# A change to a kernel

A Trainium2 kernel in Tile. Each change is traced through the code before it is run; then its result is given, and at the end why.

## The inputs

From the reference program:

~~~python
D_MODEL = 1024
BATCH = 1
SEQ = 1024
DEPTH = 1
CHUNK = 64
D_MIX = D_MODEL
SSD_WIDTH = D_MIX // 2
ATTN_WIDTH = D_MIX - SSD_WIDTH
SSD_HEAD_DIM = 64
SSD_HEADS = SSD_WIDTH // SSD_HEAD_DIM
SSD_GROUPS = 2
SSD_HPG = SSD_HEADS // SSD_GROUPS
SSD_STATE = 128
SSD_CONV = 4
SSD_CHUNK = CHUNK
XBC_DIM = SSD_WIDTH + 2 * SSD_GROUPS * SSD_STATE
ATTN_HEAD_DIM = 64
ATTN_HEADS = ATTN_WIDTH // ATTN_HEAD_DIM
LEFT_CHUNKS = 8
BAND = (LEFT_CHUNKS + 1) * CHUNK
MAX_REL = 128
N_REL = 2 * MAX_REL + 1
FFN_DIM = 2816
FFN_CONV = 3
ADA_DIM = 6 * D_MODEL
IN_SIZES = (SSD_WIDTH, XBC_DIM, SSD_HEADS, ATTN_WIDTH, ATTN_WIDTH, ATTN_WIDTH)
IN_DIM = sum(IN_SIZES)
IN_SPLITS = [int(v) for v in np.cumsum(IN_SIZES)[:-1]]
EPS = 1e-6
kernel_name = "hymba_ssd_chunkattn_convffn_adaln"
_drawn_inputs = setup_inputs
def setup_inputs(seed: int = 0) -> dict:
    key = jax.random.key(seed)
    ks = jax.random.split(key, 24)
    f32 = jnp.float32
    nrm = lambda k, shape, sc: jax.random.normal(k, shape, f32) * sc
    u = jax.random.uniform(ks[10], (DEPTH, SSD_HEADS), f32)
    dt0 = jnp.exp(u * (jnp.log(0.1) - jnp.log(0.001)) + jnp.log(0.001))
    return {
        "x": nrm(ks[0], (BATCH, SEQ, D_MODEL), 1.0),
        "c": nrm(ks[1], (BATCH, D_MODEL), 1.0),
        "norm_mix_w": 1.0 + nrm(ks[2], (DEPTH, D_MODEL), 0.05),
        "w_ada": nrm(ks[3], (DEPTH, D_MODEL, ADA_DIM), 0.02),
        "b_ada": nrm(ks[4], (DEPTH, ADA_DIM), 0.02),
        "w_in": nrm(ks[5], (DEPTH, D_MODEL, IN_DIM), D_MODEL ** -0.5),
        "ssd_conv_w": nrm(ks[6], (DEPTH, SSD_CONV, XBC_DIM), SSD_CONV ** -0.5),
        "ssd_conv_b": nrm(ks[7], (DEPTH, XBC_DIM), 0.02),
        "dt_bias": dt0 + jnp.log(-jnp.expm1(-dt0)),
        "a_log": jnp.log(jax.random.uniform(ks[8], (DEPTH, SSD_HEADS), f32, 1.0, 16.0)),
        "d_skip": 1.0 + nrm(ks[9], (DEPTH, SSD_HEADS), 0.1),
        "ssd_norm_w": 1.0 + nrm(ks[11], (DEPTH, SSD_WIDTH), 0.05),
        "rel_bias": nrm(ks[12], (DEPTH, ATTN_HEADS, N_REL), 0.5),
        "w_out": nrm(ks[13], (DEPTH, D_MIX, D_MODEL), D_MIX ** -0.5),
        "norm_ffn_w": 1.0 + nrm(ks[14], (DEPTH, D_MODEL), 0.05),
        "w_up": nrm(ks[15], (DEPTH, D_MODEL, 2 * FFN_DIM), D_MODEL ** -0.5),
        "ffn_conv_w": nrm(ks[16], (DEPTH, FFN_CONV, 2 * FFN_DIM), FFN_CONV ** -0.5),
        "w_down": nrm(ks[17], (DEPTH, FFN_DIM, D_MODEL), FFN_DIM ** -0.5),
        "final_norm_w": 1.0 + nrm(ks[18], (D_MODEL,), 0.05),
    }
def setup_inputs(seed=0):
    import zlib
    import numpy as np
    out = dict(_drawn_inputs(seed))
    spreads = {}
    factors = {'norm_mix_w': 3.016,
     'ssd_conv_b': 7.607,
     'd_skip': 27.256,
     'ssd_norm_w': 4.061,
     'rel_bias': 3.727,
     'norm_ffn_w': 2.862}
    for name, (base, spread) in spreads.items():
        noise = np.random.default_rng([zlib.crc32(name.encode()), seed]).standard_normal(out[name].shape)
        drawn = base * np.exp(spread * noise) if base else spread * noise
        out[name] = __import__('jax').numpy.asarray(drawn.astype(out[name].dtype))
    for name, factor in factors.items():
        out[name] = (out[name] * factor).astype(out[name].dtype)
    return out
~~~

## The kernel

This version passes the check below.

~~~python
from contextlib import ExitStack
import numpy as np
import concourse.bass as bass
import concourse.tile as tile
from concourse import mybir
from concourse.masks import make_identity
from concourse._compat import with_exitstack
F32 = mybir.dt.float32
F32R = mybir.dt.float32r
AF = mybir.ActivationFunctionType
ALU = mybir.AluOpType
PSUM = bass.MemoryType.PSUM
P = 128
D = 1024
S = 1024
KT = D // P
NT = S // P
H = 512
FFN = 2816
NF = FFN // P
EPS = 1e-6
WZB, ROWST, ROWST2, DTST, WOST = 5, 0, 1, 2, 3
PB = (2, 2, 1, 3)
FOLD = (0, 1, 0, 1)
UB = 4
MB1, MB2 = 1, 1
GP, GPL = {}, (0,1,2)
XL = (3, 4, 5, 6)
GROUPS = [4, 4, 4, 4, 3, 3]
B_ADA, NMIX, NFFN, SNW, SCW, SCB, FCW, DTB, ALOG, DSK = (
    0, 48, 56, 64, 68, 100, 108, 240, 248, 256)
NPK = 264
SH_M, SC_M, G_M, SH_F, SC_F, G_F = (8 * i for i in range(6))
def f32(ap):
    return ap.bitcast(F32)
@with_exitstack
def tile_block(ctx: ExitStack, tc: tile.TileContext, x, crep, pk, w_ada, w_first, w_ft, w_z,
               w_out, w_up, w_down, bias, fnw, out, dbg=None):
    nc = tc.nc
    V, A, G, T = nc.vector, nc.scalar, nc.gpsimd, nc.tensor
    def dump(name, ap):
        if dbg and name in dbg:
            nc.sync.dma_start(dbg[name], ap)
    def mm3(ps, lh, ll, rh, rl, start, stop):
        T.matmul(ps, lh, rh, start=start, stop=False)
        T.matmul(ps, lh, rl, start=False, stop=False)
        T.matmul(ps, ll, rh, start=False, stop=stop)
    def split(hi, lo, src, ehi, elo, scale=None):
        if scale is not None:
            A.activation(hi, src, AF.Copy, scale=scale)
            V.scalar_tensor_tensor(lo, src, scale, f32(hi), op0=ALU.mult, op1=ALU.subtract)
            return
        if ehi is A:
            A.activation(hi, src, AF.Copy)
        else:
            ehi.tensor_copy(hi, src)
        elo.tensor_tensor(lo, src, f32(hi), ALU.subtract)
    const = ctx.enter_context(tc.tile_pool(name="const", bufs=1))
    raw = ctx.enter_context(tc.tile_pool(name="raw", bufs=2))
    wu = ctx.enter_context(tc.tile_pool(name="wu", bufs=2))
    pkt = const.tile([P, NPK], F32, name="pkt")
    rowa = const.tile([P, D], F32, name="rowa")
    rowb = const.tile([P, D], F32, name="rowb")
    ident = const.tile([P, P], F32, name="ident")
    mhalf = const.tile([P, 8], F32, name="mhalf")
    modc = const.tile([P, 48], F32, name="modc")
    st1 = const.tile([P, 64], F32, name="st1")
    stc = [0]
    def stat(n=1):
        if stc[0] + n > 64:
            stc[0] = 0
        a = st1[:, stc[0]:stc[0] + n]
        stc[0] += n
        return a
    def rstd(ms, eps=EPS):
        n = ms.shape[-1]
        r = stat(n)
        G.tensor_scalar(ms, ms, eps, None, op0=ALU.add)
        G.tensor_tensor(r, ms, mhalf[:, 0:n], ALU.pow)
        return r
    nc.sync.dma_start(rowa, crep)
    nc.sync.dma_start(pkt, pk)
    make_identity(nc, ident)
    G.memset(mhalf, -0.5)
    def raw_tile(n=1024):
        return raw.tile([P, 1024], F32, tag="raw", name="raw_t")[:, 0:n]
    def mod_col(ft, t):
        nc.sync.dma_start(t, w_ada[ft])
        V.tensor_tensor_reduce(out=t, in0=t, in1=rowa, scale=1.0, scalar=0.0,
                               op0=ALU.mult, op1=ALU.add, accum_out=modc[:, ft:ft + 1])
    def row_of(cols, dst, psp, tag, bufs, tmp):
        for hh in range(2):
            t = tmp()
            ps = psp.tile([P, 512], F32, tag=tag, bufs=bufs, name="rowps")
            V.tensor_tensor(t.rearrange("p (a b) -> p a b", a=4),
                            ident.unsqueeze(1).to_broadcast([P, 4, P]),
                            cols[:, 4 * hh:4 * hh + 4].unsqueeze(2).to_broadcast([P, 4, P]), ALU.mult)
            T.matmul(ps, ones, t, start=True, stop=True)
            A.activation(dst[:, hh * 512:(hh + 1) * 512], ps, AF.Copy)
    def wu_pair(src, hieng, loeng, pool=None):
        t = raw_tile()
        nc.sync.dma_start(t, src)
        wh = (pool or wu).tile([P, 1024], F32R, tag="wh", name="wh")
        wl = (pool or wu).tile([P, 1024], F32R, tag="wl", name="wl")
        split(wh, wl, t, hieng, loeng)
        return wh, wl
    es_ht = ExitStack()
    htp = es_ht.enter_context(tc.tile_pool(name="htp", bufs=1, side="left"))
    hth = htp.tile([P, KT, S], F32R, name="hth")
    htl = htp.tile([P, KT, S], F32R, name="htl")
    hts_h = [hth[:, :, 0:512], hth[:, :, 512:1024]]
    hts_l = [htl[:, :, 0:512], htl[:, :, 512:1024]]
    es_y = ExitStack()
    yp = es_y.enter_context(tc.tile_pool(name="yp", bufs=1, side="right"))
    es_at = ExitStack()
    qkp = es_at.enter_context(tc.tile_pool(name="qkp", bufs=8, side="right"))
    vp = es_at.enter_context(tc.tile_pool(name="vp", bufs=2, side="right"))
    es_0 = ExitStack()
    s0 = es_0.enter_context(tc.tile_pool(name="s0", bufs=1, side="right"))
    ps0 = es_0.enter_context(tc.tile_pool(name="ps0", bufs=1, space=PSUM))
    def qk_tile(dt):
        return qkp.tile([P, 1024], dt, tag="qk", name="qk")
    V.tensor_scalar(rowb, rowa, 0.5, None, op0=ALU.mult)
    A.activation(rowa, rowb, AF.Tanh)
    V.scalar_tensor_tensor(rowa, rowa, 1.0, rowb, op0=ALU.add, op1=ALU.mult)
    amix = const.tile([P, 8], F32, name="amix")
    bmix = const.tile([P, 8], F32, name="bmix")
    affn = const.tile([P, 8], F32, name="affn")
    bffn = const.tile([P, 8], F32, name="bffn")
    def mod_scale(dst, sc, nw, kt):
        t = stat()
        V.tensor_tensor(t, modc[:, sc + kt:sc + kt + 1], pkt[:, B_ADA + sc + kt:B_ADA + sc + kt + 1],
                        ALU.add)
        V.scalar_tensor_tensor(dst[:, kt:kt + 1], t, 1.0, pkt[:, nw + kt:nw + kt + 1],
                               op0=ALU.add, op1=ALU.mult)
    def mod_shift(dst, sh, kt):
        V.tensor_tensor(dst[:, kt:kt + 1], modc[:, sh + kt:sh + kt + 1],
                        pkt[:, B_ADA + sh + kt:B_ADA + sh + kt + 1], ALU.add)
    V.tensor_scalar(pkt[:, SCW:FCW], pkt[:, SCW:FCW], 0.5, None, op0=ALU.mult)
    V.tensor_scalar(pkt[:, SNW:SCW], pkt[:, SNW:SCW], 512.0 ** 0.5, None, op0=ALU.mult)
    gw = pkt[:, FCW:DTB].rearrange("p (i s j) -> p i s j", s=2, j=3)[:, :, 0, :]
    V.tensor_scalar(gw, gw, 0.5, None, op0=ALU.mult)
    qk = {}
    def new_pair(p):
        qk[p] = dict(qh=qk_tile(F32R), ql=qk_tile(F32R), kh=qk_tile(F32R), kl=qk_tile(F32R),
                     v=vp.tile([P, NT, 2, 2, 64], F32R, tag="v", name="v"))
    def evac_qkv(p, which, hh, ps, tmp, tps):
        d = qk[p]
        c = slice(hh * 512, hh * 512 + 512)
        if which == 0:
            split(d["qh"][:, c], d["ql"][:, c], ps, A, V, scale=0.125)
        elif which == 1:
            split(d["kh"][:, c], d["kl"][:, c], ps, A, V)
        else:
            A.activation(tmp, ps, AF.Copy)
            for j in range(4):
                T.transpose(tps[:, j * P:(j + 1) * P], tmp[:, j * P:(j + 1) * P], ident)
            b = slice(4 * hh, 4 * hh + 4)
            tv = tps.rearrange("p (a h b) -> p a h b", a=4, h=2)
            split(d["v"][:, b, :, 0, :], d["v"][:, b, :, 1, :], tv, A, V)
    def norm_to(xt, dst, ms):
        A.activation(dst, xt, AF.Square, scale=1.0 / 32.0, accum_out=ms)
    def h_block(tps, a, b, kt, hh, hi, lo, tmp):
        c = slice(hh * 512, hh * 512 + 512) if hi.shape[-1] == S else slice(0, 512)
        A.activation(tmp, tps, AF.Identity, scale=a[:, kt:kt + 1], bias=b[:, kt:kt + 1])
        V.tensor_copy(hi[:, kt, c], tmp)
        V.tensor_tensor(lo[:, kt, c], tmp, f32(hi[:, kt, c]), ALU.subtract)
    wsh = s0.tile([P, KT, 768], F32R, name="wsh")
    wsl = yp.tile([P, 4096], F32R, tag="y", name="wsl")[:, 0:5 * 768].rearrange(
        "p (a b) -> p a b", a=5)
    wsl2 = s0.tile([P, 3, 768], F32R, name="wsl2")
    def ws_lo(kt):
        return wsl[:, kt, :] if kt < 5 else wsl2[:, kt - 5, :]
    xts = []
    for st in range(NT):
        xts.append(qk_tile(F32))
    for p in (0, 1):
        new_pair(p)
    for st in range(4):
        nc.sync.dma_start(xts[st], x[st * P:(st + 1) * P, :])
    def norm1(st):
        ms = stat()
        junk = s0.tile([P, D], F32, tag="junk", name="junk")
        norm_to(xts[st], junk, ms)
        r = rstd(ms)
        V.tensor_scalar(xts[st], xts[st], r, None, op0=ALU.mult)
    for st in range(4):
        norm1(st)
    for hh in range(2):
        accs = [ps0.tile([P, 512], F32, tag="acc0", bufs=6, name="acc0") for _ in range(6)]
        for kt in range(KT):
            if hh == 0:
                mod_col(SC_M + kt, wu.tile([P, 1024], F32, tag="wh", name="adat"))
                mod_scale(amix, SC_M, NMIX, kt)
                mod_col(SH_M + kt, wu.tile([P, 1024], F32, tag="wl", name="adat2"))
                mod_shift(bmix, SH_M, kt)
                t = raw_tile(768)
                nc.sync.dma_start(t, w_first[kt])
                split(wsh[:, kt, :], ws_lo(kt), t, A, V)
                for st in range(4, NT):
                    if XL[st - 4] == kt:
                        V.tensor_copy(xts[st][:, 0:1], amix[:, kt:kt + 1])
                        nc.sync.dma_start(xts[st], x[st * P:(st + 1) * P, :])
                        norm1(st)
            tps = ps0.tile([P, 512], F32, tag="tp0", bufs=2, name="tp0")
            for j in range(4):
                T.transpose(tps[:, j * P:(j + 1) * P], xts[4 * hh + j][:, kt * P:(kt + 1) * P], ident)
            tmp = s0.tile([P, 512], F32, tag="hf", bufs=1, name="hf")
            h_block(tps, amix, bmix, kt, hh, hth, htl, tmp)
            c = slice(hh * 512, hh * 512 + 512)
            for t in range(6):
                w = slice(t * P, (t + 1) * P)
                mm3(accs[t], wsh[:, kt, w], ws_lo(kt)[:, w], hth[:, kt, c], htl[:, kt, c],
                    kt == 0, kt == KT - 1)
        for t in range(6):
            tmp = tps = None
            if t % 3 == 2:
                tmp = s0.tile([P, 512], F32, tag="hf", bufs=1, name="hfv")
                tps = ps0.tile([P, 512], F32, tag="tp0", bufs=2, name="tpv")
            evac_qkv(t // 3, t % 3, hh, accs[t], tmp, tps)
    es_0.close()
    dump("qh", f32(qk[0]["qh"]))
    dump("ql", f32(qk[0]["ql"]))
    dump("hth", f32(hth[:, 0, :]))
    pp = es_at.enter_context(tc.tile_pool(name="pp", bufs=8, side="right", reuse_waits="tile"))
    bp = es_at.enter_context(tc.tile_pool(name="bp", bufs=3, side="right", reuse_waits="tile"))
    ptp = es_at.enter_context(tc.tile_pool(name="ptp", bufs=1, side="right", reuse_waits="tile"))
    es_p1 = ExitStack()
    ps1 = es_p1.enter_context(tc.tile_pool(name="ps1", bufs=1, space=PSUM, reuse_waits="tile"))
    ya = yp.tile([P, NT, 512], F32, tag="y", name="ya")
    pt = ptp.tile([P, 6, 512], F32R, name="pt")
    ptc = [0]
    def s_tile():
        return ps1.tile([P, 1024], F32, tag="s", bufs=2, name="s")
    def p_tile():
        return pp.tile([P, 640], F32, tag="p", name="p")
    def tp_tile():
        return ps1.tile([P, 512], F32, tag="tp", bufs=2, name="tp")
    def attn_scores(p, i, bt):
        d = qk[p]
        j0 = max(0, i - 4)
        n = (i - j0 + 1) * P
        off = (j0 - (i - 4)) * P
        parts = [(0, n)] if n <= 512 else [(0, 320), (320, 320)]
        st = [s_tile(), s_tile()]
        terms = [("qh", "kh"), ("qh", "kl"), ("ql", "kh")]
        for pi, (a, w) in enumerate(parts):
            for ti, (qn, kn) in enumerate(terms):
                for h in range(2):
                    r = slice(64 * h, 64 * h + 64)
                    T.matmul(st[h][:, 512 * pi:512 * pi + w], d[qn][r, i * P:(i + 1) * P],
                             d[kn][r, j0 * P + a:j0 * P + a + w], start=ti == 0, stop=ti == 2)
        res = []
        for h in range(2):
            pt_ = p_tile()
            nm, rs = stat(), stat()
            if len(parts) == 1:
                src, bsl, dst = st[h][:, 0:n], bt[h][:, off:off + n], pt_[:, 0:n]
            else:
                src = st[h].rearrange("p (a b) -> p a b", a=2)[:, :, 0:320]
                bsl = bt[h].rearrange("p (a b) -> p a b", a=2)
                dst = pt_.rearrange("p (a b) -> p a b", a=2)
            V.tensor_tensor_reduce(out=dst, in0=src, in1=bsl, scale=-1.0, scalar=3e38,
                                   op0=ALU.add, op1=ALU.min, accum_out=nm)
            pv_ = pt_[:, 0:n]
            A.activation(pv_, pv_, AF.Exp, scale=-1.0, bias=nm, accum_out=rs)
            rr = stat()
            V.reciprocal(rr, rs)
            V.tensor_scalar(pv_, pv_, rr, None, op0=ALU.mult)
            res.append(pt_)
        return res
    def attn_pv(p, u, h, p0, p1):
        d = qk[p]
        i0, i1 = 2 * u, 2 * u + 1
        lo0, lo1 = max(0, i0 - 4), max(0, i1 - 4)
        blocks = []
        for j in range(lo1, i0 + 1):
            blocks.append((j, 0, 256))
        blocks.append((i1, 128, 128))
        if lo0 < lo1:
            blocks.append((lo0, 0, 128))
        pv = ps1.tile([P, 512], F32, tag="pv", bufs=1, name="pv")[:, 0:256]
        nb = len(blocks)
        done = 0
        while done < nb:
            bank, used = [], 0
            while done + len(bank) < nb and used + blocks[done + len(bank)][2] <= 512:
                b = blocks[done + len(bank)]
                bank.append((b, used))
                used += b[2]
            tps = tp_tile()
            for (j, c0, n), o in bank:
                if c0 == 0:
                    T.transpose(tps[:, o:o + P], p0[:, (j - lo0) * P:(j - lo0 + 1) * P], ident)
                if c0 + n == 256:
                    o1 = o + P - c0
                    T.transpose(tps[:, o1:o1 + P], p1[:, (j - lo1) * P:(j - lo1 + 1) * P], ident)
            k = ptc[0] % 3
            ptc[0] += 1
            hi, lo = pt[:, 2 * k, 0:used], pt[:, 2 * k + 1, 0:used]
            split(hi, lo, tps[:, 0:used], A, V)
            for bi, ((j, c0, n), o) in enumerate(bank):
                g = done + bi
                w = d["v"][:, j, h, :, :].rearrange("p a b -> p (a b)")
                T.matmul(pv[:, c0:c0 + n], w, hi[:, o:o + n], start=g == 0, stop=False)
                T.matmul(pv[:, c0:c0 + n], w, lo[:, o:o + n], start=False, stop=g == nb - 1)
            done += len(bank)
        r = slice(64 * h, 64 * h + 64)
        tl = ptp.tile([64, 256], F32, tag="tl", bufs=2, name="tl")
        A.activation(tl, pv[64:128, :], AF.Copy)
        V.tensor_tensor(ya[r, 2 * u:2 * u + 2, p * P:(p + 1) * P],
                        pv[0:64, :].rearrange("p (a b) -> p a b", a=2),
                        tl.rearrange("p (a b) -> p a b", a=2), ALU.add)
    def attention(p, extra=()):
        extra = dict(extra)
        bt = []
        for h in range(2):
            t = bp.tile([P, 640], F32, tag="bias", name="bias")
            nc.sync.dma_start(t, bias[2 * p + h])
            G.memset(t[0:64, 576:640], -1e30)
            G.memset(t[64:128, 0:64], -1e30)
            bt.append(t)
        for u in range(4):
            pa = attn_scores(p, 2 * u, bt)
            pb = attn_scores(p, 2 * u + 1, bt)
            for fn in extra.get(u, ()):
                fn()
            for h in range(2):
                attn_pv(p, u, h, pa[h], pb[h])
    def gemm_ft(wh, wl, outs, rh, rl):
        for hh in range(2):
            for kt in range(KT):
                w = slice(kt * P, (kt + 1) * P)
                mm3(outs[hh], wh[:, w], wl[:, w], rh[hh][:, kt, :], rl[hh][:, kt, :], kt == 0,
                    kt == KT - 1)
    def gemm_part(p, which):
        if which == 0:
            new_pair(p)
        wh, wl = wu_pair(w_ft[8 + 3 * (p - 2) + which], A, G)
        outs = [ps1.tile([P, 512], F32, tag="acc", bufs=1, name="acc") for _ in range(2)]
        gemm_ft(wh, wl, outs, hts_h, hts_l)
        for hh in range(2):
            tmp = tps = None
            if which == 2:
                tmp, tps = p_tile()[:, 0:512], tp_tile()
            evac_qkv(p, which, hh, outs[hh], tmp, tps)
    def conv_silu(ft, dst, th2):
        wh, wl = wu_pair(w_ft[ft], A, G)
        ps = s_tile()
        gemm_ft(wh, wl, [ps[:, 0:512], ps[:, 512:1024]], hts_h, hts_l)
        w = [pkt[:, SCW + 4 * ft + j:SCW + 4 * ft + j + 1] for j in range(4)]
        A.activation(dst, ps, AF.Identity, scale=w[3], bias=pkt[:, SCB + ft:SCB + ft + 1])
        for j in range(1, 4):
            V.scalar_tensor_tensor(dst[:, j:S], ps[:, 0:S - j], w[3 - j], dst[:, j:S],
                                   op0=ALU.mult, op1=ALU.add)
        for hh in range(2):
            c = slice(hh * 512, hh * 512 + 512)
            th = th2()
            A.activation(th, dst[:, c], AF.Tanh)
            V.scalar_tensor_tensor(dst[:, c], th, 1.0, dst[:, c], op0=ALU.add, op1=ALU.mult)
    part = lambda p, w: (lambda: gemm_part(p, w))
    attention(0)
    for p in (1, 2):
        attention(p, {u: [part(p + 1, w) for w in ws] for u, ws in GP.items()})
        for w in GPL:
            gemm_part(p + 1, w)
    attention(3)
    es_at.close()
    xsp = es_y.enter_context(tc.tile_pool(name="xsp", bufs=1, side="right", reuse_waits="tile"))
    xs = xsp.tile([P, NT, 512], F32, name="xs")
    x1 = (ya, xs)
    es_b = ExitStack()
    bcx = es_b.enter_context(tc.tile_pool(name="bcx", bufs=1, side="right", reuse_waits="tile"))
    bt_ = [bcx.tile([P, S], F32, name=f"bt{g}") for g in range(2)]
    ct_ = [bcx.tile([P, S], F32, name=f"ct{g}") for g in range(2)]
    bcp = es_b.enter_context(tc.tile_pool(name="bcp", bufs=1, side="right", reuse_waits="tile"))
    zs = bcp.tile([P, NT, 520], F32, name="zs")
    sm = {n: bcp.tile([P, 64], F32, name="sm_" + n)
          for n in ("nx", "e", "t", "t2", "p", "dt", "adt")}
    ex3 = bcp.tile([P, 192], F32, name="ex3")
    for i, n in enumerate(("ea", "de", "cd")):
        sm[n] = ex3[:, 64 * i:64 * i + 64]
    tle1 = bcp.tile([P, 2, P], F32, name="tle1")
    tle, ones = tle1[:, 0, :], tle1[:, 1, :]
    sgt = bcp.tile([P, P], F32, name="sgt")
    G.memset(ones, 1.0)
    G.affine_select(out=tle, in_=ones, compare_op=ALU.is_ge, fill=0.0, base=0,
                    pattern=[[1, P]], channel_multiplier=-1)
    G.affine_select(out=sgt, in_=ones, compare_op=ALU.is_gt, fill=0.0, base=0,
                    pattern=[[-1, P]], channel_multiplier=1)
    na = bcp.tile([P, 8], F32, name="na")
    es_t = ExitStack()
    wzp = es_t.enter_context(tc.tile_pool(name="wzp", bufs=1, side="right", reuse_waits="tile"))
    def th512():
        return wzp.tile([P, 512], F32, tag="th", bufs=2, name="th")
    for g in range(2):
        conv_silu(4 + g, bt_[g], th512)
        conv_silu(6 + g, ct_[g], th512)
    for ft in range(4):
        xt = bcp.tile([P, S], F32, tag="rm", bufs=2, name="xst")
        conv_silu(ft, xt, th512)
        for hh in range(2):
            tps = tp_tile()
            for j in range(4):
                T.transpose(tps[:, j * P:(j + 1) * P], xt[:, (4 * hh + j) * P:(4 * hh + j + 1) * P],
                            ident)
            A.activation(xs[:, 4 * hh:4 * hh + 4, ft * P:(ft + 1) * P],
                         tps.rearrange("p (a b) -> p a b", a=4), AF.Copy)
    wop_ = []
    halves = [slice(0, 512), slice(512, 1024)]
    order = [4, 5, 6, 7, 0, 1, 2, 3]
    def wout_weights(dh, js):
        ws = []
        for j in js:
            if dh == 0 and j < 2:
                wh = wu.tile([P, 1024], F32R, tag="wh", name="wh")
                wl = wu.tile([P, 1024], F32R, tag="wl", name="wl")
            else:
                wh = wop_[0].tile([P, 1024], F32R, tag=f"woh{dh}{j}", name="woh")
                wl = wop_[0].tile([P, 1024], F32R, tag=f"wol{dh}{j}", name="wol")
            t = raw_tile()
            for b in range(2):
                nc.sync.dma_start(t[:, b * 512:(b + 1) * 512], w_out[order[2 * j + b], :, halves[dh]])
            tv = t.rearrange("p (a b) -> p a b", a=2)
            (V if FOLD[j] else G).tensor_tensor(
                tv, tv, rowb[:, halves[dh]].unsqueeze(1).to_broadcast([P, 2, 512]), ALU.mult)
            split(wh, wl, t, A, V)
            ws += [(wh[:, 0:512], wl[:, 0:512]), (wh[:, 512:1024], wl[:, 512:1024])]
        return ws
    def wz_weights(ch):
        ws = []
        for a in range(4):
            th_ = wzp.tile([P, 2, 260], F32R, tag="wzh", bufs=WZB, name="wzh")
            tl_ = wzp.tile([P, 2, 260], F32R, tag="wzl", bufs=WZB, name="wzl")
            t = raw_tile(520)
            nc.sync.dma_start(t, w_z[ch, :, a * 520:(a + 1) * 520])
            split(th_, tl_, t.rearrange("p (a b) -> p a b", a=2), A, V, scale=0.5)
            ws.append((th_, tl_))
        return ws
    def z_tile(ch, st, wz):
        if st % 4 < 2:
            ps = ps1.tile([P, 512], F32, tag=("acc", "pv")[st % 4], bufs=1, name="zps")[:, 0:260]
        else:
            ps = s_tile()[:, 0:260]
        c = slice(st * P, (st + 1) * P)
        for kt in range(KT):
            mm3(ps, hth[:, kt, c], htl[:, kt, c], wz[kt // 2][0][:, kt % 2, :],
                wz[kt // 2][1][:, kt % 2, :], kt == 0, kt == KT - 1)
        nz = 260
        th = th512()
        A.activation(th[:, 0:nz], ps[:, 0:nz], AF.Tanh)
        V.scalar_tensor_tensor(zs[:, st, ch * 260:ch * 260 + nz], th[:, 0:nz], 1.0, ps[:, 0:nz],
                               op0=ALU.add, op1=ALU.mult)
        if ch == 1:
            V.scalar_tensor_tensor(zs[:, st, 512:520], ps[:, 252:260], 2.0,
                                   pkt[:, DTB:DTB + 8], op0=ALU.mult, op1=ALU.add)
    def dt_prep():
        dtr = zs[:, :, 512:520]
        c8 = lambda t: t.rearrange("p (c h) -> p c h", c=8)
        V.scalar_tensor_tensor(c8(sm["nx"]), dtr, -1.0, dtr, op0=ALU.mult, op1=ALU.min)
        A.activation(sm["e"], sm["nx"], AF.Exp)
        A.activation(na, pkt[:, ALOG:ALOG + 8], AF.Exp)
        V.tensor_scalar(sm["t"], sm["e"], 2.0, None, op0=ALU.add)
        V.reciprocal(sm["t"], sm["t"])
        V.tensor_tensor(sm["t"], sm["t"], sm["e"], ALU.mult)
        V.tensor_tensor(sm["t2"], sm["t"], sm["t"], ALU.mult)
        V.tensor_scalar(sm["p"], sm["t2"], 1.0 / 15.0, None, op0=ALU.mult)
        for k in range(6, 0, -1):
            V.scalar_tensor_tensor(sm["p"], sm["p"], 1.0 / (2 * k + 1), sm["t2"], op0=ALU.add,
                                   op1=ALU.mult)
        V.scalar_tensor_tensor(sm["p"], sm["p"], 1.0, sm["t"], op0=ALU.add, op1=ALU.mult)
        V.tensor_scalar(c8(sm["t"]), dtr, 0.0, None, op0=ALU.max)
        V.scalar_tensor_tensor(sm["dt"], sm["p"], 2.0, sm["t"], op0=ALU.mult, op1=ALU.add)
        V.scalar_tensor_tensor(sm["adt"].rearrange("p (c h) -> p c h", c=8),
                               sm["dt"].rearrange("p (c h) -> p c h", c=8), -1.0,
                               na.unsqueeze(1).to_broadcast([P, 8, 8]), op0=ALU.mult, op1=ALU.mult)
        dps = tp_tile()
        for i, m in enumerate((tle, sgt, ones)):
            T.matmul(dps[:, 64 * i:64 * i + 64], m, sm["adt"], start=True, stop=True)
        A.activation(ex3, dps[:, 0:192], AF.Exp)
    for kt in range(KT):
        mod_col(G_M + kt, bcp.tile([P, S], F32, tag="rm", bufs=2, name="mt"))
    wz = wz_weights(1)
    for st in range(NT):
        z_tile(1, st, wz)
    wz = wz_weights(0)
    gcol = const.tile([P, 16], F32, name="gcol")
    gbias = [pkt[:, B_ADA + o:B_ADA + o + 8] for o in (G_M, G_F)]
    V.tensor_tensor(gcol[:, 0:8], modc[:, G_M:G_M + 8], pkt[:, B_ADA + G_M:B_ADA + G_M + 8], ALU.add)
    for st in range(NT):
        z_tile(0, st, wz)
        if st == ROWST:
            row_of(gcol[:, 0:8], rowb, ps1, "tp", 2, th512)
        if st == DTST:
            dt_prep()
        if st == WOST:
            ws0 = wout_weights(0, (0, 1))
    es_t.close()
    es_p1.close()
    es_ht.close()
    es_w = ExitStack()
    wop = es_w.enter_context(tc.tile_pool(name="wop", bufs=1, side="left", reuse_waits="tile"))
    wop_.append(wop)
    es_p2b = ExitStack()
    ps2b = es_p2b.enter_context(tc.tile_pool(name="ps2b", bufs=1, space=PSUM, side="left",
                                             reuse_waits="tile"))
    es_p2a = ExitStack()
    ps2a = es_p2a.enter_context(tc.tile_pool(name="ps2a", bufs=1, space=PSUM, side="right",
                                             reuse_waits="tile"))
    sp = es_b.enter_context(tc.tile_pool(name="sp", bufs=1, side="right", reuse_waits="tile"))
    def hb(n, c):
        return sm[n][:, c * 8:c * 8 + 8].unsqueeze(2).to_broadcast([P, 8, 64])
    def h8(ap):
        return ap.rearrange("p (h d) -> p h d", h=8)
    state = [sp.tile([P, 512], F32, name=f"state{i}") for i in range(2)]
    snw_b = pkt[:, SNW:SNW + 4].unsqueeze(2).to_broadcast([P, 4, P])
    def x_tile():
        return ps2b.tile([P, 512], F32, tag="x", bufs=PB[1], name="xps")
    def ssd_tile(name):
        return ps2a.tile([P, 512], F32, tag="ssd", bufs=PB[3], name=name)
    xdts = []
    def ssd_chunk(c):
        cs = slice(c * P, (c + 1) * P)
        prev, cur = state[c % 2], state[(c + 1) % 2]
        rm = bcp.tile([P, S], F32, tag="rm", bufs=2, name="rm").rearrange("p (h l) -> p h l", h=8)
        V.tensor_tensor(rm, tle.unsqueeze(1).to_broadcast([P, 8, P]),
                        sm["adt"][:, c * 8:c * 8 + 8].unsqueeze(2).to_broadcast([P, 8, P]), ALU.mult)
        xdts.append(0)
        xdts[c] = xdt = bcp.tile([P, 512], F32, tag="xdt", bufs=2, name="xdt")
        xdd = bcp.tile([P, 512], F32, tag="xdd", bufs=2, name="xdd")
        V.tensor_tensor(h8(xdt), h8(xs[:, c, :]), hb("dt", c), ALU.mult)
        G.tensor_tensor(h8(xdd), h8(xdt), hb("de", c), ALU.mult)
        cbp = x_tile()
        for g in range(2):
            T.matmul(cbp[:, g * P:(g + 1) * P], bt_[g][:, cs], ct_[g][:, cs], start=True, stop=True)
        for g in range(2):
            T.transpose(cbp[:, (2 + g) * P:(3 + g) * P], bt_[g][:, cs], ident)
        cb = sp.tile([P, 4, P], F32, tag="cb", bufs=2, name="cb")
        V.tensor_tensor(cb.rearrange("p (a b) l -> p a b l", a=2),
                        cbp.rearrange("p (a b l) -> p a b l", a=2, b=2),
                        tle1.unsqueeze(2).to_broadcast([P, 2, 2, P]), ALU.mult)
        ms_ = []
        for g in range(2):
            sg = ps2a.tile([P, 512], F32, tag="seg", bufs=PB[2], name="sg")
            T.matmul(sg, sgt, rm[:, 4 * g:4 * g + 4, :].rearrange("p h l -> p (h l)"), start=True,
                     stop=True)
            m = sp.tile([P, 4, P], F32, tag="m", bufs=2, name="m")
            A.activation(m, sg.rearrange("p (h l) -> p h l", h=4), AF.Exp)
            V.tensor_tensor(m, m, cb[:, g:g + 1, :].to_broadcast([P, 4, P]), ALU.mult)
            ms_.append(m)
        ydp = ssd_tile("ydp")
        for h in range(8):
            T.matmul(ydp[:, h * 64:h * 64 + 64], ms_[h // 4][:, h % 4, :], xdt[:, h * 64:h * 64 + 64],
                     start=True, stop=True)
        y = sp.tile([P, 512], F32, tag="yy", bufs=2, name="yy")
        G.tensor_tensor(h8(y), h8(xs[:, c, :]),
                        pkt[:, DSK:DSK + 8].unsqueeze(2).to_broadcast([P, 8, 64]), ALU.mult)
        V.tensor_tensor(y, ydp, y, ALU.add)
        t = sp.tile([P, 512], F32, tag="yt", bufs=2, name="yt")
        if c > 0:
            yop = ssd_tile("yop")
            for g in range(2):
                T.matmul(yop[:, g * 256:g * 256 + 256], ct_[g][:, cs], prev[:, g * 256:g * 256 + 256],
                         start=True, stop=True)
            V.tensor_tensor(h8(t), h8(yop), hb("ea", c), ALU.mult)
        if c < NT - 1:
            stp = ssd_tile("stp")
            for g in range(2):
                T.matmul(stp[:, g * 256:g * 256 + 256], cb[:, 2 + g, :],
                         xdd[:, g * 256:g * 256 + 256], start=True, stop=True)
            if c > 0:
                G.tensor_tensor(h8(cur), h8(prev), hb("cd", c), ALU.mult)
                V.tensor_tensor(cur, stp, cur, ALU.add)
            else:
                A.activation(cur, stp, AF.Copy)
        if c > 0:
            V.tensor_tensor(y, y, t, ALU.add)
        V.tensor_tensor(y, y, zs[:, c, 0:512], ALU.mult)
        ms = stat()
        A.activation(t, y, AF.Square, accum_out=ms)
        r = rstd(ms, 512.0 * EPS)
        V.tensor_scalar(y, y, r, None, op0=ALU.mult)
        tps = x_tile()
        for j in range(4):
            T.transpose(tps[:, j * P:(j + 1) * P], y[:, j * P:(j + 1) * P], ident)
        V.tensor_tensor(xs[:, c, :].rearrange("p (a b) -> p a b", a=4),
                        tps.rearrange("p (a b) -> p a b", a=4), snw_b, ALU.mult)
    def wout_tile(st):
        xr = [wop.tile([P, 512], F32, tag="xr", bufs=2, name="xr") for _ in range(2)]
        for dh in range(2):
            nc.sync.dma_start(xr[dh], x[st * P:(st + 1) * P, halves[dh]])
        ps = [ps2b.tile([P, 512], F32, tag="wo", bufs=PB[0], name="wops") for _ in range(2)]
        for part in range(2):
            yh = wop.tile([P, 4, P], F32R, tag=f"yh{part}", bufs=2, name="yh")
            yl = wop.tile([P, 4, P], F32R, tag=f"yl{part}", bufs=2, name="yl")
            split(yh, yl, x1[part][:, st, :].rearrange("p (a b) -> p a b", a=4), A, V)
            for dh in range(2):
                for k in range(4):
                    w = ws[dh][4 * part + k]
                    mm3(ps[dh], yh[:, k, :], yl[:, k, :], w[0], w[1], part == 0 and k == 0,
                        part == 1 and k == 3)
        for dh in range(2):
            V.tensor_tensor(x1[dh][:, st, :], ps[dh], xr[dh], ALU.add)
    ws = [ws0, []]
    ws[1] += wout_weights(1, (0, 1))
    ws[0] += wout_weights(0, (2, 3))
    ws[1] += wout_weights(1, (2, 3))
    def mods(kt):
        def mt():
            t = raw_tile()
            V.tensor_copy(t[:, 0:1], xdts[kt][:, 0:1])
            return t
        mod_col(SC_F + kt, mt())
        mod_scale(affn, SC_F, NFFN, kt)
        mod_col(SH_F + kt, mt())
        mod_shift(bffn, SH_F, kt)
        mod_col(G_F + kt, mt())
    for c in range(NT):
        ssd_chunk(c)
        mods(c)
    V.tensor_tensor(gcol[:, 8:16], modc[:, G_F:G_F + 8], pkt[:, B_ADA + G_F:B_ADA + G_F + 8], ALU.add)
    row_of(gcol[:, 8:16], rowa, ps2b, "x", PB[1],
           lambda: sp.tile([P, 512], F32, tag="yt", bufs=2, name="gt"))
    for st in range(NT):
        wout_tile(st)
    es_b.close()
    es_p2a.close()
    def norm_x1(st, t):
        m = [stat(), stat()]
        for dh in range(2):
            A.activation(t[:, halves[dh]], x1[dh][:, st, :], AF.Square, scale=1.0 / 32.0,
                         accum_out=m[dh])
        ms, r = stat(), stat()
        V.scalar_tensor_tensor(ms, m[0], EPS, m[1], op0=ALU.add, op1=ALU.add)
        G.tensor_tensor(r, ms, mhalf[:, 0:1], ALU.pow)
        return r
    es_h = ExitStack()
    h2h, h2l = [], []
    for hh in range(2):
        h2p = es_h.enter_context(tc.tile_pool(name=f"h2p{hh}", bufs=1, side="right", reuse_waits="tile"))
        h2h.append(h2p.tile([P, KT, 512], F32R, name=f"h2h{hh}"))
        h2l.append(h2p.tile([P, KT, 512], F32R, name=f"h2l{hh}"))
        if hh == 1:
            es_w.close()
        es_n = ExitStack()
        n2 = es_n.enter_context(tc.tile_pool(name=f"n2{hh}", bufs=1, side=("right", "left")[hh],
                                             reuse_waits="tile"))
        xh = []
        for j in range(4):
            t = n2.tile([P, D], F32, tag=f"xh{j}", name="xh")
            r = norm_x1(4 * hh + j, t)
            for dh in range(2):
                V.tensor_scalar(t[:, halves[dh]], x1[dh][:, 4 * hh + j, :], r, None, op0=ALU.mult)
            xh.append(t)
        for kt in range(KT):
            tps = x_tile()
            for j in range(4):
                T.transpose(tps[:, j * P:(j + 1) * P], xh[j][:, kt * P:(kt + 1) * P], ident)
            tmp = n2.tile([P, 512], F32, tag="hf2", bufs=2, name="hf2")
            h_block(tps, affn, bffn, kt, hh, h2h[hh], h2l[hh], tmp)
        es_n.close()
    es_f = ExitStack()
    fp = es_f.enter_context(tc.tile_pool(name="fp", bufs=1, side="left", reuse_waits="tile"))
    fq = es_f.enter_context(tc.tile_pool(name="fq", bufs=1, side="right", reuse_waits="tile"))
    es_p2b.close()
    ps3u = es_f.enter_context(tc.tile_pool(name="ps3u", bufs=1, space=PSUM, side="right",
                                           reuse_waits="tile"))
    ps3 = es_f.enter_context(tc.tile_pool(name="ps3", bufs=1, space=PSUM, side="left",
                                          reuse_waits="tile"))
    gh = fp.tile([P, 4, S], F32R, name="gh")
    gl = fp.tile([P, 4, S], F32R, name="gl")
    def ffn_u(i, k):
        acc = []
        for s in range(2):
            wh, wl = wu_pair(w_up[i, s], A, V, fq if (2 * i + s) % 3 == 2 else None)
            ps = [ps3u.tile([P, 512], F32, tag="u", bufs=UB, name="u") for _ in range(2)]
            w = [pkt[:, FCW + 6 * i + 3 * s + j:FCW + 6 * i + 3 * s + j + 1] for j in range(3)]
            ab = fq.tile([P, 2, 514], F32, tag=f"a{s}", name=f"a{s}")
            a = ab[:, :, 0:512]
            gemm_ft(wh, wl, ps, h2h, h2l)
            V.memset(ab[:, 0, 512:514], 0.0)
            for hh in range(2):
                n = 514 if hh == 0 else 512
                A.activation(a[:, hh, :], ps[hh], AF.Copy, scale=w[2])
                for j in range(1, 3):
                    e = min(512 + j, n)
                    V.scalar_tensor_tensor(ab[:, hh, j:e], ps[hh][:, 0:e - j], w[2 - j], ab[:, hh, j:e],
                                           op0=ALU.mult, op1=ALU.add)
            V.tensor_tensor(ab[:, 1, 0:2], ab[:, 1, 0:2], ab[:, 0, 512:514], ALU.add)
            acc.append(a)
        th = fq.tile([P, 2, 512], F32, tag="th", name="fth")
        A.activation(th, acc[0], AF.Tanh)
        V.scalar_tensor_tensor(th, th, 1.0, acc[0], op0=ALU.add, op1=ALU.mult)
        V.tensor_tensor(th, th, acc[1], ALU.mult)
        split(gh[:, k, :].rearrange("p (a b) -> p a b", a=2),
              gl[:, k, :].rearrange("p (a b) -> p a b", a=2), th, A, V)
    def wd_weights(k0, n, c):
        ws = []
        for k in range(n):
            t = raw_tile(c.stop - c.start)
            nc.sync.dma_start(t, w_down[k0 + k, :, c])
            G.tensor_tensor(t, t, rowa[:, c], ALU.mult)
            wh = fq.tile([P, 512], F32R, tag="wdh", bufs=6, name="wdh")
            wl = fq.tile([P, 512], F32R, tag="wdl", bufs=6, name="wdl")
            split(wh, wl, t, A, V)
            ws.append((wh, wl))
        return ws
    def down_tile(st, dh, ws):
        ps = ps3.tile([P, 512], F32, tag="d", bufs=8 - UB, name="dn")
        n = len(ws)
        for k in range(n):
            mm3(ps, gh[:, k, st * P:(st + 1) * P], gl[:, k, st * P:(st + 1) * P], ws[k][0], ws[k][1],
                k == 0, k == n - 1)
        V.tensor_tensor(x1[dh][:, st, :], ps, x1[dh][:, st, :], ALU.add)
    k0 = 0
    for gi, n in enumerate(GROUPS):
        for k in range(n):
            ffn_u(k0 + k, k)
        if gi == 0:
            nc.sync.dma_start(rowb, fnw)
        if gi < len(GROUPS) - 1:
            for dh in range(2):
                wd = wd_weights(k0, n, halves[dh])
                for st in range(NT):
                    down_tile(st, dh, wd)
        else:
            wd = [wd_weights(k0, n, c) for c in halves]
            for st in range(NT):
                for dh in range(2):
                    down_tile(st, dh, wd[dh])
                t = fq.tile([P, 2, 514], F32, tag=f"a{st % 2}", name="fin").rearrange(
                    "p a b -> p (a b)")[:, 0:S]
                r = norm_x1(st, t)
                for dh in range(2):
                    V.scalar_tensor_tensor(t[:, halves[dh]], x1[dh][:, st, :], r, rowb[:, halves[dh]],
                                           op0=ALU.mult, op1=ALU.mult)
                    nc.sync.dma_start(out[st * P:(st + 1) * P, halves[dh]], t[:, halves[dh]])
        k0 += n
    es_f.close()
    es_h.close()
    es_y.close()
def _layout(i):
    a = {k: np.asarray(v) for k, v in i.items()}
    w_in = a["w_in"][0]
    cols = lambda v, n: v.reshape(n, P).T
    ex = lambda v: np.broadcast_to(v.reshape(1, -1), (P, v.size))
    fcw = a["ffn_conv_w"][0].reshape(3, 2, NF, P).transpose(3, 2, 1, 0).reshape(P, -1)
    pk = np.concatenate([
        cols(a["b_ada"][0], 48), cols(a["norm_mix_w"][0], 8), cols(a["norm_ffn_w"][0], 8),
        cols(a["ssd_norm_w"][0], 4),
        a["ssd_conv_w"][0].reshape(4, 8, P).transpose(2, 1, 0).reshape(P, -1),
        cols(a["ssd_conv_b"][0], 8), fcw, ex(a["dt_bias"][0]), ex(a["a_log"][0]), ex(a["d_skip"][0])],
        axis=1)
    wq, wk, wv = (w_in[:, 1544 + 512 * j:1544 + 512 * (j + 1)] for j in range(3))
    pairs = [w[:, p * P:(p + 1) * P] for p in range(4) for w in (wq, wk, wv)]
    w_first = np.concatenate(pairs[0:6], axis=1).reshape(KT, P, 768)
    ft = [w_in[:, 512 + P * j:512 + P * (j + 1)] for j in range(8)] + pairs[6:]
    w_ft = np.stack([w.reshape(KT, P, P).transpose(1, 0, 2).reshape(P, KT * P) for w in ft])
    wz = np.concatenate([w_in[:, 0:512], w_in[:, 1536:1544]], axis=1)
    w_z = wz.reshape(KT, P, 2, 260).transpose(2, 1, 0, 3).reshape(2, P, KT * 260)
    w_up = a["w_up"][0].reshape(KT, P, 2, NF, P).transpose(3, 2, 1, 0, 4).reshape(NF, 2, P, KT * P)
    r = np.arange(P)[:, None] - np.arange(640)[None, :] + 512
    idx = np.clip(r, -128, 128) + 128
    arrs = dict(
        x=a["x"][0], crep=np.broadcast_to(a["c"], (P, D)), pk=pk,
        w_ada=a["w_ada"][0].T.reshape(48, P, D), w_first=w_first, w_ft=w_ft, w_z=w_z,
        w_out=a["w_out"][0].reshape(KT, P, D), w_up=w_up, w_down=a["w_down"][0].reshape(NF, P, D),
        bias=a["rel_bias"][0][:, idx], fnw=np.broadcast_to(a["final_norm_w"][None, :], (P, D)))
    return {k: np.ascontiguousarray(v) for k, v in arrs.items()}
def kernel(**inputs):
    import concourse.bacc as bacc
    from concourse.bass_utils import run_bass_kernel_spmd
    nc = bacc.Bacc("TRN2", target_bir_lowering=False, num_devices=1)
    arrays, args = {}, []
    for name, v in _layout(inputs).items():
        arrays[f"in_{name}_dram"] = v
        args.append(nc.dram_tensor(f"in_{name}_dram", v.shape, mybir.dt.from_np(v.dtype),
                                   kind="ExternalInput").ap())
    o = nc.dram_tensor("out_0_dram", (S, D), F32, kind="ExternalOutput").ap()
    with tile.TileContext(nc) as tc:
        tile_block(tc, *args, o)
    r = run_bass_kernel_spmd(nc, [arrays], core_ids=[0])
    return np.asarray(r.results[0]["out_0_dram"]).reshape(1, S, D)
~~~

## The check

Each version is built for the chip and then run in the instruction-level simulator with its race detector on. The run must end, and the outputs must be finite and agree with the reference within bounds. A version can fail by a data race, a semaphore race, a deadlock, NaN or inf, wrong values, a read of memory that it has not written, or a refusal by the build. The simulator fills memory that was never written with NaN and refuses most reads of bytes that still belong to an earlier tile. Tile gives a tile its slot at its first write; tiles of one tag take their slots in the order in which the code first writes them, while other ready work may be reordered; a deadlock over slots is found when the kernel is built.

## Change 1, to the kernel above

~~~diff
--- before.py
+++ after.py
@@ -23,7 +23,7 @@
 PB = (2, 2, 1, 3)
 FOLD = (0, 1, 0, 1)
 UB = 4
-MB1, MB2 = 1, 1
+MC = 512
 GP, GPL = {}, (0,1,2)
 XL = (3, 4, 5, 6)
 GROUPS = [4, 4, 4, 4, 3, 3]
@@ -88,7 +88,7 @@
         nc.sync.dma_start(t, w_ada[ft])
         V.tensor_tensor_reduce(out=t, in0=t, in1=rowa, scale=1.0, scalar=0.0,
                                op0=ALU.mult, op1=ALU.add, accum_out=modc[:, ft:ft + 1])
-    def row_of(cols, dst, psp, tag, bufs, tmp):
+    def row_of(cols, dst, psp, tag, bufs, ones, tmp):
         for hh in range(2):
             t = tmp()
             ps = psp.tile([P, 512], F32, tag=tag, bufs=bufs, name="rowps")
@@ -393,12 +393,24 @@
     wzp = es_t.enter_context(tc.tile_pool(name="wzp", bufs=1, side="right", reuse_waits="tile"))
     def th512():
         return wzp.tile([P, 512], F32, tag="th", bufs=2, name="th")
+    def late(src):
+        t = raw_tile()
+        V.tensor_copy(t[:, 0:1], src)
+        return t
+    def mods(kt, src):
+        mod_col(SC_F + kt, late(src))
+        mod_scale(affn, SC_F, NFFN, kt)
+        mod_col(SH_F + kt, late(src))
+        mod_shift(bffn, SH_F, kt)
     for g in range(2):
         conv_silu(4 + g, bt_[g], th512)
+        mods(2 * g, bt_[g][:, MC:MC + 1])
         conv_silu(6 + g, ct_[g], th512)
+        mods(2 * g + 1, ct_[g][:, MC:MC + 1])
     for ft in range(4):
         xt = bcp.tile([P, S], F32, tag="rm", bufs=2, name="xst")
         conv_silu(ft, xt, th512)
+        mods(4 + ft, xt[:, MC:MC + 1])
         for hh in range(2):
             tps = tp_tile()
             for j in range(4):
@@ -490,7 +502,7 @@
     for st in range(NT):
         z_tile(0, st, wz)
         if st == ROWST:
-            row_of(gcol[:, 0:8], rowb, ps1, "tp", 2, th512)
+            row_of(gcol[:, 0:8], rowb, ps1, "tp", 2, ones, th512)
         if st == DTST:
             dt_prep()
         if st == WOST:
@@ -518,15 +530,13 @@
         return ps2b.tile([P, 512], F32, tag="x", bufs=PB[1], name="xps")
     def ssd_tile(name):
         return ps2a.tile([P, 512], F32, tag="ssd", bufs=PB[3], name=name)
-    xdts = []
     def ssd_chunk(c):
         cs = slice(c * P, (c + 1) * P)
         prev, cur = state[c % 2], state[(c + 1) % 2]
         rm = bcp.tile([P, S], F32, tag="rm", bufs=2, name="rm").rearrange("p (h l) -> p h l", h=8)
         V.tensor_tensor(rm, tle.unsqueeze(1).to_broadcast([P, 8, P]),
                         sm["adt"][:, c * 8:c * 8 + 8].unsqueeze(2).to_broadcast([P, 8, P]), ALU.mult)
-        xdts.append(0)
-        xdts[c] = xdt = bcp.tile([P, 512], F32, tag="xdt", bufs=2, name="xdt")
+        xdt = bcp.tile([P, 512], F32, tag="xdt", bufs=2, name="xdt")
         xdd = bcp.tile([P, 512], F32, tag="xdd", bufs=2, name="xdd")
         V.tensor_tensor(h8(xdt), h8(xs[:, c, :]), hb("dt", c), ALU.mult)
         G.tensor_tensor(h8(xdd), h8(xdt), hb("de", c), ALU.mult)
@@ -605,22 +615,8 @@
     ws[1] += wout_weights(1, (0, 1))
     ws[0] += wout_weights(0, (2, 3))
     ws[1] += wout_weights(1, (2, 3))
-    def mods(kt):
-        def mt():
-            t = raw_tile()
-            V.tensor_copy(t[:, 0:1], xdts[kt][:, 0:1])
-            return t
-        mod_col(SC_F + kt, mt())
-        mod_scale(affn, SC_F, NFFN, kt)
-        mod_col(SH_F + kt, mt())
-        mod_shift(bffn, SH_F, kt)
-        mod_col(G_F + kt, mt())
     for c in range(NT):
         ssd_chunk(c)
-        mods(c)
-    V.tensor_tensor(gcol[:, 8:16], modc[:, G_F:G_F + 8], pkt[:, B_ADA + G_F:B_ADA + G_F + 8], ALU.add)
-    row_of(gcol[:, 8:16], rowa, ps2b, "x", PB[1],
-           lambda: sp.tile([P, 512], F32, tag="yt", bufs=2, name="gt"))
     for st in range(NT):
         wout_tile(st)
     es_b.close()
@@ -678,10 +674,12 @@
             ab = fq.tile([P, 2, 514], F32, tag=f"a{s}", name=f"a{s}")
             a = ab[:, :, 0:512]
             gemm_ft(wh, wl, ps, h2h, h2l)
-            V.memset(ab[:, 0, 512:514], 0.0)
             for hh in range(2):
                 n = 514 if hh == 0 else 512
                 A.activation(a[:, hh, :], ps[hh], AF.Copy, scale=w[2])
+                if hh == 0:
+                    V.tensor_scalar(ab[:, 0, 512:514], ab[:, 0, 510:512], 0.0, 0.0, op0=ALU.min,
+                                    op1=ALU.max)
                 for j in range(1, 3):
                     e = min(512 + j, n)
                     V.scalar_tensor_tensor(ab[:, hh, j:e], ps[hh][:, 0:e - j], w[2 - j], ab[:, hh, j:e],
@@ -694,6 +692,15 @@
         V.tensor_tensor(th, th, acc[1], ALU.mult)
         split(gh[:, k, :].rearrange("p (a b) -> p a b", a=2),
               gl[:, k, :].rearrange("p (a b) -> p a b", a=2), th, A, V)
+    for kt in range(KT):
+        t = raw_tile()
+        V.tensor_copy(t[:, 0:1], f32(h2l[0][:, kt, 0:1]))
+        mod_col(G_F + kt, t)
+    V.tensor_tensor(gcol[:, 8:16], modc[:, G_F:G_F + 8], gbias[1], ALU.add)
+    ones2 = fq.tile([P, P], F32, name="ones2")
+    G.memset(ones2, 1.0)
+    row_of(gcol[:, 8:16], rowa, ps3, "d", 8 - UB, ones2,
+           lambda: fq.tile([P, 2, 512], F32, tag="th", name="gt")[:, 0, :])
     def wd_weights(k0, n, c):
         ws = []
         for k in range(n):
~~~

### Trace

1. The diff, in order.
- `MB1, MB2` go and `MC = 512` arrives.
- `row_of` takes `ones` as a parameter.
- New `late`/`mods(kt, src)` run in the conv phase; they touch tag `raw`, `modc`, `affn`, `bffn` and the stat ring.
- The first `row_of` call passes `ones`.
- `xdts` goes.
- The old `mods`, the G_F gate sum and the `row_of` into `rowa` through `ps2b` and `sp` go.
- In `ffn_u` a `tensor_scalar` after the first activation replaces the memset of `ab[:, 0, 512:514]`.
- A block before `wd_weights` makes the G_F columns, `ones2` in `fq`, and `rowa` through `ps3` tag `d`.

2. Names. Does anything printed still use a removed name? `MB1` and `MB2` occur only in their definition. `xdts` occurred only in the old `mods` and two lines of `ssd_chunk`, all changed. The two calls of `row_of` supply seven arguments in the order `cols, dst, psp, tag, bufs, ones, tmp`. `gbias[1]` is `pkt[:, B_ADA + 40:B_ADA + 48]`, the slice that the removed line used, and the list is built before `gcol` is first filled. No name is dangling.

3. Coverage of the FFN columns. g=0 gives kt 0 and 1, g=1 gives 2 and 3, and ft 0..3 gives 4..7. All eight columns of `affn` and `bffn` are thus written, from `modc` columns SC_F=32..39 and SH_F=24..31, before `h_block(tps, affn, bffn, ...)`. The multiplier `rowa` holds silu(c) since the start, and its next overwrite is now the late `row_of`. The later G_M calls of `mod_col` rely on the same contents. `rowb` changes at `ROWST`, but `mod_col` does not read it.

4. The read `bt_[g][:, MC:MC + 1]`. Is column 512 written by then? `A.activation(dst, ps, ...)` writes all 1024 columns, the tap loop updates j..1023, and the silu line for hh=1 rewrites 512..1023. `mods` is written after that call, so Tile orders the copy behind it. `xt` is likewise complete, and its slot of tag `rm` is held until the copy and the transposes have run. The DMA in `mod_col` then overwrites all 1024 words of `t`, including the column-0 marker, as a tracked write after write on the same tile.

5. Could the two `raw` slots deadlock? The order is conv 4's weights (slot 0), the SC_F tile for kt 0 (slot 1), the SH_F tile (slot 0), then conv 6's weights (slot 1).
- The SC_F tile's first write waits for conv 4, whose weights were loaded and split earlier, so nothing later is needed.
- The SH_F tile needs slot 0, which is free after conv 4's split.
- Conv 6's weights need the SC_F reduce, which needs only its DMA and `rowa`.
- In the middle, ft=1: `xt` takes the other `rm` slot, and its weights wait for kt 4's SC_F reduce.
- Last, ft=3: kt 7's tiles drain before the tiles of `wz_weights` need them.
Each edge points backwards in code order. The DMA queue may stand idle behind such a wait, which costs time only.

6. The stat ring. `mod_scale` takes one word per kt and consumes it in the next instruction. The shift in ring position changes only which column of `st1` is used. No value printed lives across 64 further allocations: `norm_x1` and `attn_scores` use theirs at once.

7. The tail in `ffn_u`. With hh=0, the activation writes `ab[:, 0, 0:512]`. The new instruction then reads 510:512 and writes 512:514. For finite x, max(min(x,0),0) is zero; the sign of the zero is harmless to the additions. Are the bytes written before they are read? 510 and 511 come from the activation just above. The tap j=1 has e=513 and adds `ps[0][:, 0:512]` to 1..512; j=2 has e=514 and adds to 2..513. Both follow the zeroing and overlap its output, so they are ordered behind it. With hh=1, n=512, and the branch is skipped. Input and output are disjoint, so the two-port overlap hazard that the Trainium skill's Vector engine page describes does not arise. Both operands are fp32 in SBUF with immediates, which is legal.

8. First write of `ab` moves from the memset to the activation. Tags `a0` and `a1` have one slot each, and the order of tiles within each tag is unchanged: i=0, 1, ..., then the `fin` tiles. The final add on `ab[:, 1, 0:2]` still finds both of its inputs written.

9. The late G_F block. `h2l[0]` is written by `h_block` in the hh=0 trip, and `es_h` closes at the end, so `f32(h2l[0][:, kt, 0:1])` reads live, written bytes through a bitcast that `split` also uses. Eight raw tiles alternate between two slots: trip 0 in one, trip 1 in the other, trip 2 after trip 0's reduce, up to trip 7. Each reduce reads `rowa` as silu(c). `gcol[:, 8:16]` follows all eight columns of `modc[:, 40:48]`. `row_of` then overwrites `rowa`, which Tile holds behind those reads, and `wd_weights` reads the gate afterwards.

10. Does `row_of` still read the closed `ones`? `es_b` has closed, but the parameter is `ones2`, memset by `G.memset(ones2, 1.0)` in SBUF, legal there. The matmul is fp32 on both sides, as in the earlier call, with K=128 and 512 columns, exactly one 2 KiB bank, `start=True, stop=True`.

11. Scratch of `row_of`. Tag `th` in `fq` has one slot. Trip hh=0 writes `[:, 0, :]`, 512 words, all that the matmul reads. Trip hh=1 waits for that matmul. The first `ffn_u` then writes its whole `th`. Half 1 of `gt` is never read. The a=4 rearrangement divides 512 by 128.

12. PSUM. Tag `d` has 8−4=4 banks and `u` has 4, eight in all; `row_of` reuses `d` with the same shape and count. Its two banks go back after the activations into `rowa`, before the first `down_tile` depends on them. The removed use of `ps2b` tag `x` leaves no wait behind: `x_tile` users have their own dependencies.

13. Space in the FFN phase, bytes per partition.
- const: 1056+4096+4096+512+32+192+256+128+64 = 10432.
- raw 8192 and wu 16384: 35008 running.
- gh, gl 32768: 67776.
- ya and xs 32768: 100544.
- four h2 tiles 65536: 166080.
- fq: wh, wl 8192; a0, a1 of 4112 padded to 4128 each, 8256; th 4096; wdh, wdl 24576; total 45120: 211200.
- ones2 512: 211712.
The Trainium skill's SBUF page gives about 208 KiB usable on trn2, from 224 less 16, which is 212992. There remain about 1,200 bytes. No other pool is open: `es_w`, `es_b`, `es_n`, `es_ht` and `es_at` are closed.

14. Removed ordering. The old block made `rowa` before `wout_tile`. Nothing between there and the new block reads `rowa`: `wout_tile` uses `ws`, already folded with `rowb`, and `h_block` uses `affn` and `bffn`. `rowb` is reloaded with `fnw` only at gi=0, after the wout folds.

15. Weighing. No race, unwritten read or slot cycle appears, and the arithmetic of the gates and the convolution tail is the same. The riskiest new access is the late `row_of` over `rowa` with a fresh ones matrix; it is closed by the position of `mod_col(G_F + kt, t)` ahead of it and by `G.memset(ones2, 1.0)`. The slim remaining risk is the margin of about 1,200 bytes. The forecast is a pass.

Verdict before the run: it passes the check (chance of passing: 90 in 100).

### Result

The version passed the check.

## Why change 1 passed

A near version deadlocked:

~~~text
DeadlockException: Deadlock detected!
  line 785, in kernel: with tile.TileContext(nc) as tc:
~~~

From that version to this one:

~~~diff
--- before.py
+++ after.py
@@ -89,5 +89,5 @@
         V.tensor_tensor_reduce(out=t, in0=t, in1=rowa, scale=1.0, scalar=0.0,
                                op0=ALU.mult, op1=ALU.add, accum_out=modc[:, ft:ft + 1])
-    def row_of(cols, dst, psp, tag, bufs, tmp):
+    def row_of(cols, dst, psp, tag, bufs, ones, tmp):
         for hh in range(2):
             t = tmp()
@@ -503,5 +503,5 @@
         z_tile(0, st, wz)
         if st == ROWST:
-            row_of(gcol[:, 0:8], rowb, ps1, "tp", 2, th512)
+            row_of(gcol[:, 0:8], rowb, ps1, "tp", 2, ones, th512)
         if st == DTST:
             dt_prep()
@@ -698,5 +698,7 @@
         mod_col(G_F + kt, t)
     V.tensor_tensor(gcol[:, 8:16], modc[:, G_F:G_F + 8], gbias[1], ALU.add)
-    row_of(gcol[:, 8:16], rowa, ps3, "d", 8 - UB,
+    ones2 = fq.tile([P, P], F32, name="ones2")
+    G.memset(ones2, 1.0)
+    row_of(gcol[:, 8:16], rowa, ps3, "d", 8 - UB, ones2,
            lambda: fq.tile([P, 2, 512], F32, tag="th", name="gt")[:, 0, :])
     def wd_weights(k0, n, c):
~~~

The change could most easily have broken at the late `row_of` into `rowa`. It runs in the FFN phase, after `es_b.close()` has released `bcp`, the pool of `tle1`, and `ones = tle1[:, 1, :]` is a view of that tile. The version holds because `ones2 = fq.tile(...)`, `G.memset(ones2, 1.0)` and the parameter `ones` make `T.matmul(ps, ones, t, ...)` read a live tile of an open pool.

The near version has the same late call without that argument, so the matmul reads the closed `ones`. Its build ended in `DeadlockException` on leaving `with tile.TileContext(nc) as tc:`. The message names no pair. Likely the cycle is this: the release of `tle1` depends on all its accessors, the late matmul now among them; the FFN tiles that take over that right-side space wait for the release; and the matmul itself waits, through `mod_col(G_F + kt, t)`, `h2l[0]` and the `fq` scratch `gt`, for tiles of that space. The rule comes from the code and the message, with Tile's release depending on every accessor. The other two hunks only thread the argument through.

On a chip. No chip run of this version is shown, and a pass in the simulator leaves that open.

The trace in hindsight. Step 10 decided it: it asks about the closed `ones` and closes the doubt with `ones2`. It does not say that such a read would end in a slot deadlock. Step 13 leaves about 1,200 bytes; the recount 10432+8192+16384+32768+32768+65536+45120+512 = 211712 agrees, and the passing build settles that the space suffices. Step 5's backward-edge argument over the `raw` slots is likewise borne out for the build. Step 2 is off in one count: `xdts` also had its definition `xdts = []`, outside `ssd_chunk`, which the diff removes too, so its finding that no name dangles stands.

To carry over. When a call moves past a pool's close in Tile, list every tile that the helper captures from the enclosing scope, not only its arguments, and check that each one's pool is still open at the new place.
